# A change to a kernel

A Trainium2 kernel in raw Bass for eight cores. Each change is traced through the code before it is run; then its result is given, and at the end why.

## The inputs

From the reference program:

~~~python
D_MODEL = 2048
BATCH = 1
SEQ = 16384
DEPTH = 1
MIX_WIDTH = D_MODEL
CONV_WIDTH = D_MODEL // 2
ATTN_WIDTH = MIX_WIDTH - CONV_WIDTH
HEAD_DIM = 64
N_HEADS = ATTN_WIDTH // HEAD_DIM
N_KV_HEADS = 2
GQA_GROUP = N_HEADS // N_KV_HEADS
KV_WIDTH = N_KV_HEADS * HEAD_DIM
CONV_KERNEL = 31
WINDOW = 128
BLOCK = 128
ROPE_THETA = 500000.0
ROTARY_DIM = HEAD_DIM // 4
RMS_EPS = 1e-6
LN_EPS = 1e-5
NEG_INF = -1e30
SPLIT_SIZES = (ATTN_WIDTH, KV_WIDTH, KV_WIDTH, ATTN_WIDTH,
               CONV_WIDTH, CONV_WIDTH, CONV_WIDTH)
IN_COLS = sum(SPLIT_SIZES)
SPLIT_POINTS = tuple(int(v) for v in np.cumsum(SPLIT_SIZES)[:-1])
kernel_name = "hymba_conformer_swa_sink_hybrid"
def setup_inputs(seed: int = 0) -> dict:
    key = jax.random.key(seed)
    ks = jax.random.split(key, 16)
    f32 = jnp.float32
    x = jax.random.normal(ks[0], (BATCH, SEQ, D_MODEL), f32)
    positions = jnp.broadcast_to(jnp.arange(SEQ, dtype=jnp.int32), (BATCH, SEQ))
    pre_norm_g = 1.0 + 0.05 * jax.random.normal(ks[1], (DEPTH, D_MODEL), f32)
    w_in = jax.random.normal(ks[2], (DEPTH, D_MODEL, IN_COLS), f32) * D_MODEL ** -0.5
    b_in = 0.02 * jax.random.normal(ks[3], (DEPTH, IN_COLS), f32)
    sinks = jax.random.normal(ks[4], (DEPTH, N_HEADS), f32)
    w_dw = jax.random.normal(ks[5], (DEPTH, CONV_KERNEL, CONV_WIDTH), f32) * CONV_KERNEL ** -0.5
    b_dw = 0.02 * jax.random.normal(ks[6], (DEPTH, CONV_WIDTH), f32)
    conv_ln_g = 1.0 + 0.05 * jax.random.normal(ks[7], (DEPTH, CONV_WIDTH), f32)
    conv_ln_b = 0.02 * jax.random.normal(ks[8], (DEPTH, CONV_WIDTH), f32)
    w_pw = jax.random.normal(ks[9], (DEPTH, CONV_WIDTH, CONV_WIDTH), f32) * CONV_WIDTH ** -0.5
    b_pw = 0.02 * jax.random.normal(ks[10], (DEPTH, CONV_WIDTH), f32)
    w_out = jax.random.normal(ks[11], (DEPTH, MIX_WIDTH, D_MODEL), f32) * MIX_WIDTH ** -0.5
    b_out = 0.02 * jax.random.normal(ks[12], (DEPTH, D_MODEL), f32)
    post_norm_g = 1.0 + 0.05 * jax.random.normal(ks[13], (DEPTH, D_MODEL), f32)
    return {"x": x, "positions": positions, "pre_norm_g": pre_norm_g, "w_in": w_in, "b_in": b_in,
            "sinks": sinks, "w_dw": w_dw, "b_dw": b_dw, "conv_ln_g": conv_ln_g, "conv_ln_b": conv_ln_b,
            "w_pw": w_pw, "b_pw": b_pw, "w_out": w_out, "b_out": b_out, "post_norm_g": post_norm_g}
~~~

## The kernel

This version passes the check below. Parts that the changes do not touch are left out, as marked.

~~~python
import contextlib
import numpy as np
import concourse.bass as bass
import concourse.mybir as mybir
from concourse.bass_utils import run_bass_kernel_spmd
F32 = mybir.dt.float32
BF16 = mybir.dt.bfloat16
I32 = mybir.dt.int32
U8 = mybir.dt.uint8
U16 = mybir.dt.uint16
ALU = mybir.AluOpType
AF = mybir.ActivationFunctionType
SELF_SYNC = {'pe': False, 'act': True, 'dve': True, 'pool': True, 'sp': False}
# ... lines 14 to 30 left out
        self.waits = []
        self.marked = False
        self.dma = None
        self.rank = 0
        self.kn = None
class Ctx:
    ENGS = ('pe', 'act', 'dve', 'pool', 'sp')
# ... lines 38 to 57 left out
    def dsem(self, name):
        s = self.stack.enter_context(self.nc.semaphore("ds_" + name))
        d = _DSem(s, name)
        self.dsems.append(d)
        return d
# ... lines 63 to 65 left out
    def _flat(L):
        out = []
        for t in L:
            if isinstance(t, T):
                out.append(t)
# ... lines 71 to 73 left out
    def _emit(self, E, fn, R, W, dma=None, nowait=False, group=False):
        R = self._flat(R)
        W = self._flat(W)
        deps = []
        if not nowait:
            for t in R:
                if t.w is not None:
                    deps.append(t.w)
            for t in W:
                if t.w is not None:
                    deps.append(t.w)
# ... lines 85 to 88 left out
        for d in deps:
            if d[0] == 'eng':
                _, Fe, seq = d
# ... lines 92 to 97 left out
                op.waits.append(d)
# ... lines 99 to 102 left out
            else:
                _, ds, val = d
# ... lines 105 to 110 left out
                op.waits.append(d)
# ... lines 112 to 114 left out
        self.ops[E].append(op)
# ... lines 116 to 129 left out
    def op(self, E, fn, R=(), W=()):
        return self._emit(E, fn, R, W)
    def dma(self, E, out, in_, ds, R=(), W=(), nowait=False, group=False, **kw):
        return self._emit(E, lambda e: e.dma_start(out=out, in_=in_, **kw), R, W, dma=ds, nowait=nowait, group=group)
    def finish(self, out_sems):
        nc = self.nc
        op = _Op('sp', None, len(self.ops['sp']))
        for ds in out_sems:
            op.waits.append(('dma', ds, ds.count))
        self.ops['sp'].append(op)
# ... lines 140 to 173 left out
        with nc.Block() as block:
            block.tensor(replay('pe'))
            block.scalar(replay('act'))
            block.vector(replay('dve'))
            block.gpsimd(replay('pool'))
            block.sync(replay('sp'))
D = 2048
SEQ = 16384
NCORES = 8
TPC = SEQ // NCORES
HALO = 128
SUP = 1024
NSUP = TPC // SUP
NJ = SUP // 128
NTIL = TPC // 128 + 1
INC = 5376
RMS_EPS = 1e-6
LN_EPS = 1e-5
PI = float(np.pi)
BLK = 512
HW = 32 + SUP
C_BGLUV = 0
C_BGLUG = 8
C_BGC = 16
C_BGA = 24
C_BDW = 32
C_LNG = 40
C_LNB = 48
C_BPW = 56
C_SINK = 64
C_FLAG = 80
C_INVF = 81
C_ID = 89
NCA = C_ID + 128
C_MCUR = NCA
C_MPREV = C_MCUR + 128
C_MSEL = C_MPREV + 128
C_MADD = C_MSEL + 128
C_WDW = C_MADD + 128
C_EYE4 = C_WDW + 8 * 32
NCP = C_EYE4 + 32
class Buf:
    __slots__ = ("ap", "ts", "off", "nbytes")
    def __init__(self, ap, ts, off, nbytes):
        self.ap = ap
        self.ts = ts
        self.off = off
        self.nbytes = nbytes
# ... lines 222 to 234 stand in the diff
    nc = bass.Bass("TRN2", target_bir_lowering=False)
    x_ext = nc.dram_tensor("x_ext", [TPC + HALO, D], F32, kind="ExternalInput").ap()
    pos_t = nc.dram_tensor("pos_t", [128, NTIL], I32, kind="ExternalInput").ap()
    w_in = nc.dram_tensor("w_in", [128, 16 * INC], F32, kind="ExternalInput").ap()
    w_out = nc.dram_tensor("w_out", [128, 16 * D], F32, kind="ExternalInput").ap()
    w_pw = nc.dram_tensor("w_pw", [128, 8 * 1024], F32, kind="ExternalInput").ap()
    cpack_d = nc.dram_tensor("cpack", [128, NCP], F32, kind="ExternalInput").ap()
    gpre_d = nc.dram_tensor("gpre_bc", [128, D], F32, kind="ExternalInput").ap()
    gpost_d = nc.dram_tensor("gpost_bc", [128, D], F32, kind="ExternalInput").ap()
    bout_d = nc.dram_tensor("bout_bc", [128, D], F32, kind="ExternalInput").ap()
    bqkv_d = nc.dram_tensor("bqkv_bc", [128, 1280], F32, kind="ExternalInput").ap()
    out_d = nc.dram_tensor("out", [TPC, D], F32, kind="ExternalOutput").ap()
    def wv(src, col0, ncols, k0=0, nk=16, kt=16):
        return src[:, col0 * kt + k0 * ncols:col0 * kt + (k0 + nk) * ncols].rearrange("p (k n) -> p k n", n=ncols)
    cx = Ctx(nc)
    with cx:
        O_XT = 9216
        O_MIX = O_XT + 36864
        O_WB = O_MIX + 32768
        O_Y = O_WB + 32768
        O_Z = O_Y + 32768
        O_KV = O_Z + 16384
        O_CV = O_KV + 7168
        O_AT = O_CV + 17920
        ARENA = O_AT + 26624
        arena = cx.sb("arena", [128, ARENA], U8)
        BT = [T(f"blk{i}") for i in range(ARENA // BLK)]
        def mk(off, shape, dt):
            n = int(np.prod(shape))
            nb = n * _esz(dt)
            assert off % 4 == 0 and off + nb <= ARENA, (off, nb)
            ap = arena[:, off:off + nb].bitcast(dt)
            if len(shape) == 2:
                ap = ap.rearrange("p (a b) -> p a b", b=shape[1])
            elif len(shape) == 3:
                ap = ap.rearrange("p (a b c) -> p a b c", b=shape[1], c=shape[2])
            elif len(shape) == 4:
                ap = ap.rearrange("p (a b c d) -> p a b c d", b=shape[1], c=shape[2], d=shape[3])
            return Buf(ap, BT[off // BLK:(off + nb - 1) // BLK + 1], off, nb)
        class Bump:
            def __init__(self, start, end):
                self.p = start
                self.end = end
            def __call__(self, shape, dt, align=BLK):
                self.p = (self.p + align - 1) // align * align
                b = mk(self.p, shape, dt)
                self.p += b.nbytes
                assert self.p <= self.end, (self.p, self.end)
                return b
        bp = Bump(0, O_XT)
        def own(shape, dt, name):
            b_ = bp(shape, dt, align=32)
            return Buf(b_.ap, [T(name)], b_.off, b_.nbytes)
# ... lines 288 to 290 left out
        idn = own([128], BF16, "idn")
        nsink = own([16], F32, "nsink")
        bgh = own([8], F32, "bgh")
        ones_f = own([128], F32, "ones_f")
        cs = own([NTIL, 16], F32, "cs")
        smb = [own([8], F32, "sm%d" % i) for i in range(4)]
        sml = own([16], F32, "sml")
        smp = [own([8], F32, "smp%d" % i) for i in range(4)]
        tail = own([8, 32], BF16, "tail")
        kvt = own([3, 128], BF16, "kvt")
        ast = [{n: own([8], F32, n + str(i)) for n in ("nmx", "nm", "esi", "es", "rsum", "den", "rden")} for i in range(3)]
        cpack = [cpa, cpb_]
        class _CP:
            def __getitem__(self, key):
                c = key[1]
                if c.stop <= NCA:
                    return cpa.ap[:, c]
                return cpb_.ap[:, c.start - NCA:c.stop - NCA]
        cp = _CP()
        ident_bf = idn.ap
        mcur_bf = cst_bf.ap[:, 0, :]
        mprev_bf = cst_bf.ap[:, 1, :]
        msel_u = cst_bf.ap[:, 2, :].bitcast(U16)
        psum = cx.ps("psum", [128, 4096], F32)
        bank = [psum[:, i * 512:(i + 1) * 512] for i in range(8)]
        bank_bf = [b.bitcast(BF16) for b in bank]
        BK = [T(f"bk{i}") for i in range(8)]
        rot = {"list": list(range(8)), "i": 0}
        def nbank():
            L = rot["list"]
            b = L[rot["i"] % len(L)]
            rot["i"] += 1
            return b
        s_c = cx.dsem("const")
        s_c2 = cx.dsem("const2")
        s_c3 = cx.dsem("const3")
        s_wq = [cx.dsem("wq%d" % i) for i in range(4)]
        s_gpre = cx.dsem("gpre")
        s_bqkv = cx.dsem("bqkv")
        s_bkv = cx.dsem("bkv")
        s_gpost = cx.dsem("gpost")
        s_bout = cx.dsem("bout")
        s_x = [cx.dsem("x%d" % i) for i in range(5)]
        s_wb = [cx.dsem("wb0"), cx.dsem("wb1")]
        s_kvw = cx.dsem("kvw")
        s_kvw2 = cx.dsem("kvw2")
        s_wo = [cx.dsem("wo0"), cx.dsem("wo1")]
        s_o = [cx.dsem("o%d" % i) for i in range(3)]
        s_x4 = cx.dsem("xr4")
        s_ss = [cx.dsem("ss%d" % i) for i in range(2)]
        scr = nc.dram_tensor("scr", [2, 128, HW], BF16, kind="Internal").ap()
# ... lines 342 to 347 stand in the diff
        s_w3 = [cx.dsem("w3%d" % i) for i in range(2)]
        s_oq = [cx.dsem("oq%d" % i) for i in range(4)]
        XT0 = mk(O_XT, [16, 1152], BF16)
        XT1 = mk(O_XT, [16, 1024], BF16)
        class Pair:
            def __init__(self, name):
                self.a = T(name + "a")
                self.b = T(name + "b")
                self.ts = [self.a, self.b]
        xt_t = [[Pair(f"xt{s}_{j}") for j in range(9)] for s in range(2)]
        def xcol(s, j):
            return j * 128 if s == 0 else (j - 1) * 128
        MIX = mk(O_MIX, [16, SUP], BF16)
        mix_t = [[T(f"mx{k}_{j}") for j in range(NJ)] for k in range(16)]
        mixc = [mk(O_MIX + k * 2048, [SUP], BF16) for k in range(16)]
        WQ0 = mk(O_WB, [2, 16, 256], BF16).ap
        WBUF = [mk(O_WB + i * 16384, [16, 512], BF16) for i in range(2)]
        WO = [mk(O_Y + i * 16384, [16, 512], BF16) for i in range(2)]
        kT = mk(O_KV, [2, 1152], BF16)
        kT_t = [T(f"kt{j}") for j in range(9)]
        V = mk(O_KV + 4608, [9, 2, 64], BF16)
        V_t = [T(f"v{j}") for j in range(9)]
        yT = [[mk(O_Y + c * 4096 + h * 2048, [512], F32) for h in range(2)] for c in range(8)]
        zT = [mk(O_Z + c * 2048, [SUP], BF16) for c in range(8)]
        gateA = [mk(O_Z + c * 2048, [SUP], BF16) for c in range(8)]
        rs = mk(O_CV, [4, HW], BF16)
        hglu = [mk(O_CV + 8704 + i * 2560, [HW], BF16) for i in range(2)]
        diag = [mk(O_CV + 13824 + i * 2048, [8, 4, 32], BF16) for i in range(2)]
        pos_i = mk(O_CV, [NTIL], I32)
        pos_f = mk(O_CV + 512, [NTIL], F32)
        ang = mk(O_CV + 1024, [NTIL, 8], F32)
        rr_us = [mk(O_CV + o_, [NTIL, 8], F32) for o_ in (2048, 5120)]
        rr_k = mk(O_CV + 3072, [NTIL, 8], I32)
        rr_kf = mk(O_CV + 4096, [NTIL, 8], F32)
        C1 = 6.28125
        C2 = float(2 * np.pi - 6.28125)
        def rope_tables():
            cx.op('dve', lambda e: e.tensor_copy(out=pos_f.ap, in_=pos_i.ap), R=[pos_i], W=[pos_f])
            cx.op('dve', lambda e: e.tensor_tensor(
                out=ang.ap, in0=pos_f.ap.unsqueeze(2).broadcast_to([128, NTIL, 8]),
                in1=cp[:, C_INVF:C_INVF + 8].unsqueeze(1).broadcast_to([128, NTIL, 8]), op=ALU.mult),
                R=[pos_f, cpa], W=[ang])
            for which in range(2):
                rr_u = rr_us[which]
                shift = 0.25 if which == 0 else 0.0
                lo, hi = (-1.5 * PI, 0.5 * PI) if which == 0 else (-PI, PI)
                cx.op('dve', lambda e, shift=shift, rr_u=rr_u: e.tensor_scalar(
                    out=rr_u.ap, in0=ang.ap, scalar1=float(1.0 / (2 * np.pi)), scalar2=shift,
                    op0=ALU.mult, op1=ALU.add), R=[ang], W=[rr_u])
# ... lines 397 to 434 left out
        def wload(src, col0, R=()):
# ... lines 436 to 452 left out
        def p1_load(s, j, n, bufs, R=()):
# ... lines 454 to 457 left out
            cx.dma('sp', xb.ap, x_ext[row:row + 128, :], s_x[i], R=R, W=[xb] + extra)
        def p1_sq(s, j, n, bufs, junk=None):
            xs, xns, gp = bufs
            xb = xs[n % len(xs)]
            out = junk or xns[n % len(xns)]
            sm = smp[n % 4]
            extra = xt_t[0] if s == 1 and j == 1 else []
            cx.op('act', lambda e: e.activation(out=out.ap, in_=xb.ap, func=AF.Square, accum_out=sm.ap[:, 0:1]),
                  R=[xb], W=[out, sm] + extra)
            cx.op('act', lambda e: e.activation(out=sm.ap[:, 1:2], in_=sm.ap[:, 0:1], func=AF.Sqrt, scale=1.0 / D,
                                                bias=RMS_EPS), R=[sm], W=[sm])
        def p1_n(s, j, n, bufs):
            xs, xns, gp = bufs
            xb = xs[n % len(xs)]
            xn = xns[n % len(xns)]
            sm = smp[n % 4]
            rsb = sm.ap[:, 1:2]
            cx.op('dve', lambda e: e.reciprocal(out=rsb, in_=rsb), R=[sm], W=[sm])
            cx.op('dve', lambda e: e.scalar_tensor_tensor(
                out=xn.ap, in0=xb.ap, scalar=rsb, in1=gp.ap, op0=ALU.mult, op1=ALU.mult),
                R=[xb, sm, gp], W=[xn])
            return xn
        def p1_a(s, j, n, bufs):
            p1_sq(s, j, n, bufs)
            return p1_n(s, j, n, bufs)
        def p1_b(s, j, xn):
            bA, bB = nbank(), nbank()
            for k in range(16):
                bb = bA if k < 8 else bB
                cx.op('pe', lambda e, k=k, bb=bb: e.transpose(
                    out=bank_bf[bb][:, (k % 8) * 128:(k % 8 + 1) * 128],
                    in_=xn.ap[:, k * 128:(k + 1) * 128], identity=ident_bf),
                    R=[xn, idn], W=[BK[bb]])
            xv = (XT0 if s == 0 else XT1).ap
            c0 = xcol(s, j)
            extra = xt_t[0] if s == 1 and j == 1 else []
            cx.op('act', lambda e: e.copy(
                out=xv[:, 0:8, c0:c0 + 128],
                in_=bank_bf[bA].rearrange("p (k n) -> p k n", n=128)), R=[BK[bA]], W=[xt_t[s][j].a] + extra)
            cx.op('dve', lambda e: e.tensor_copy(
                out=xv[:, 8:16, c0:c0 + 128],
                in_=bank_bf[bB].rearrange("p (k n) -> p k n", n=128)), R=[BK[bB]], W=[xt_t[s][j].b] + extra)
        out_t = [T("out%d" % i) for i in range(NSUP * NJ)]
        nxt = {}
        def superblock(s):
            row0 = s * SUP
            xv = (XT0 if s == 0 else XT1).ap
            xts = xt_t[s]
            def xh(j, k):
                return xts[j].a if k < 8 else xts[j].b
            at = Bump(O_CV, O_AT)
# ... lines 509 to 515 stand in the diff
            rk2 = [at([2, 2, 8], F32) for _ in range(2)]
            if s == 0:
                KVW = mk(O_Z, [16, 256], BF16)
                kvh = [mk(O_Z + 4096 * h, [8, 256], BF16) for h in range(2)]
                bq = mk(O_Z + 8192, [1024], F32)
                bkv = mk(O_Z + 12288, [256], F32)
            else:
                KVW = mk(O_Z, [16, 256], BF16)
                kvh = [KVW, KVW]
                bq = mk(O_XT + 32768, [1024], F32)
                bkv = at([256], F32)
            def rope(src3, dst3, H, jg, r1, r2, RS_, RD_, E='dve', P='act'):
                u = src3[:, :, 0:16].rearrange("p h (t e) -> p h t e", e=8)
                cosb = cs.ap[:, jg, 0:8].unsqueeze(1).unsqueeze(1).broadcast_to([128, H, 2, 8])
                sinb = cs.ap[:, jg, 8:16].unsqueeze(1).unsqueeze(1).broadcast_to([128, H, 2, 8])
                a1 = r1.ap[:, 0:H, :, :]
                a2 = r2.ap[:, 0:H, :, :]
                cx.op(E, lambda e: e.tensor_tensor(out=a1, in0=u, in1=cosb, op=ALU.mult), R=[cs] + RS_, W=[r1])
                cx.op(E, lambda e: e.tensor_tensor(out=a2, in0=u, in1=sinb, op=ALU.mult), R=[cs] + RS_, W=[r2])
                cx.op(E, lambda e: e.tensor_tensor(out=dst3[:, :, 0:8], in0=a1[:, :, 0, :], in1=a2[:, :, 1, :],
                                                       op=ALU.subtract), R=[r1, r2], W=RD_)
                cx.op(E, lambda e: e.tensor_tensor(out=dst3[:, :, 8:16], in0=a1[:, :, 1, :], in1=a2[:, :, 0, :],
                                                       op=ALU.add), R=[r1, r2], W=RD_)
                if P is None:
                    return
                if P == 'act':
                    cx.op('act', lambda e: e.copy(out=dst3[:, :, 16:64], in_=src3[:, :, 16:64]), R=RS_, W=RD_)
                else:
                    cx.op(P, lambda e: e.tensor_copy(out=dst3[:, :, 16:64], in_=src3[:, :, 16:64]), R=RS_, W=RD_)
            cnt = {"kv": 0, "q": 0}
            def kv_a(j):
                n = cnt["kv"]
                cnt["kv"] += 1
                kf, kb, r1, r2 = kvf[n % 3], kb2[n % 3], rk1[n % 2], rk2[n % 2]
                c0 = xcol(s, j)
                b = nbank()
                for k in range(16):
                    cx.op('pe', lambda e, k=k: e.matmul(
                        out=bank[b][:, 0:256], lhsT=xv[:, k, c0:c0 + 128], rhs=KVW.ap[:, k, :],
                        start=(k == 0), stop=(k == 15)), R=[kvh[k // 8], xh(j, k)], W=[BK[b]])
                cx.op('dve', lambda e: e.tensor_tensor(out=kf.ap, in0=bank[b][:, 0:256], in1=bkv.ap,
                                                       op=ALU.add), R=[BK[b], bkv], W=[kf])
                rope(kf.ap[:, 0:128].rearrange("p (h d) -> p h d", d=64), kb.ap[:, :, 0, :], 2, s * 8 + j, r1, r2, [kf], [kb])
                cx.op('dve', lambda e: e.tensor_copy(out=kb.ap[:, :, 1, :], in_=kb.ap[:, :, 0, :]), R=[kb], W=[kb])
                cx.op('dve', lambda e: e.tensor_copy(
                    out=V.ap[:, j, :, :], in_=kf.ap[:, 128:256].rearrange("p (h d) -> p h d", d=64)),
                    R=[kf], W=[V_t[j]])
                return kb
            def kv_b(j, kb):
                bt = nbank()
                for g in range(2):
                    cx.op('pe', lambda e, g=g: e.transpose(
                        out=bank_bf[bt][:, g * 128:(g + 1) * 128], in_=kb.ap[:, g, :, :].rearrange("p a d -> p (a d)"),
                        identity=ident_bf), R=[kb, idn], W=[BK[bt]])
                cx.op('act', lambda e: e.copy(
                    out=kT.ap[:, :, j * 128:(j + 1) * 128],
                    in_=bank_bf[bt][:, 0:256].rearrange("p (g n) -> p g n", n=128)), R=[BK[bt]], W=[kT_t[j]])
            def q_h(b, j, wp, h):
                c0 = xcol(s, j)
                for k in range(16):
                    cx.op('pe', lambda e, k=k: e.matmul(
                        out=bank[b][:, h * 256:(h + 1) * 256], lhsT=xv[:, k, c0:c0 + 128], rhs=WQ0[:, h, k, :],
                        start=(k == 0), stop=(k == 15)), R=[wp[h][k // 8], xh(j, k)], W=[BK[b]])
# ... lines 579 to 585 stand in the diff
                    for k in range(16):
                        if g == 0:
                            cx.op('pe', lambda e, k=k: e.matmul(
                                out=bank[b].rearrange("p (h n) -> p h n", h=2), lhsT=xv[:, k, c0:c0 + 128], rhs=WQ0[:, :, k, :],
                                start=(k == 0), stop=(k == 15)), R=[wq[0][k // 8], wq[1][k // 8], xh(j, k)], W=[BK[b]])
                        else:
                            cx.op('pe', lambda e, k=k: e.matmul(
                                out=bank[b], lhsT=xv[:, k, c0:c0 + 128], rhs=wq.ap[:, k, :],
                                start=(k == 0), stop=(k == 15)), R=[wq, xh(j, k)], W=[BK[b]])
                cx.op('dve', lambda e: e.tensor_tensor(
                    out=f.ap, in0=bank[b], in1=bq.ap[:, g * 512:(g + 1) * 512], op=ALU.add),
                    R=[BK[b], bq], W=[f])
# ... lines 598 to 603 stand in the diff
                    cx.op('pe', lambda e, t=t: e.transpose(
                        out=bank_bf[bt][:, t * 128:(t + 1) * 128], in_=b_.ap[:, t * 128:(t + 1) * 128],
                        identity=ident_bf), R=[b_, idn], W=[BK[bt]])
                cx.op('act', lambda e: e.copy(
                    out=MIX.ap[:, 4 * g:4 * g + 4, (j - 1) * 128:j * 128],
                    in_=bank_bf[bt][:, 0:512].rearrange("p (t n) -> p t n", n=128)),
                    R=[BK[bt]], W=[mix_t[4 * g + t][j - 1] for t in range(4)])
            lag = []
            def later(f, depth=2):
                lag.append(f)
                while len(lag) > depth - 1:
                    lag.pop(0)()
            def drain():
                while lag:
                    lag.pop(0)()
            rot["list"] = list(range(8))
            if s == 0:
                bufs = p1_bufs(0)
                gp = bufs[2]
                grow = mk(O_AT, [D], F32)
                wslot["n"] = 1
                wq0 = [[mk(O_WB + h * 8192 + q * 4096, [8, 256], BF16) for q in range(2)] for h in range(2)]
                wq0f = wq0[0] + wq0[1]
                cx.dma('sp', grow.ap[0:1, :], gpre_d[0:1, :], s_gpre, W=[grow], nowait=True)
                p1_load(0, 1, 0, bufs)
                cx.dma('sp', pos_i.ap, pos_t, s_c2, W=[pos_i], nowait=True)
                cx.dma('sp', cpa.ap, cpack_d[:, 0:NCA], s_c, W=[cpa], nowait=True)
                order = [1, 2, 3, 4, 5, 6, 7, 8, 0]
                for n in (1, 2):
                    p1_load(0, order[n], n, bufs)
                cx.dma('sp', bkv.ap, bqkv_d[:, 1024:1280], s_bkv, W=[bkv])
                p1_load(0, order[3], 3, bufs)
                for h, sem in ((0, s_kvw), (1, s_kvw2)):
                    cx.dma('pool', kvh[h].ap, wv(w_in, 1024, 256, 8 * h, 8), sem, R=[bufs[0][0]], W=[kvh[h]])
                for i in range(4):
                    cx.dma('pool', wq0f[i].ap, wv(w_in, 256 * (i // 2), 256, 8 * (i % 2), 8), s_wq[i], W=[wq0f[i]])
                p1_load(0, order[4], 4, bufs, R=[wq0f[2]])
                cx.dma('sp', bq.ap, bqkv_d[:, 0:1024], s_bqkv, W=[bq])
                onesr = mk(O_AT + 8192, [128], F32)
                cx.op('dve', lambda e: e.memset(onesr.ap, 1.0), W=[onesr])
                cx.op('act', lambda e: e.activation(out=smp[3].ap[:, 0:1], in_=onesr.ap[:, 0:1], func=AF.Sqrt),
                      R=[onesr], W=[smp[3]])
                cx.op('dve', lambda e: e.tensor_copy(out=idn.ap, in_=cp[:, C_ID:C_ID + 128]), R=[cpa], W=[idn])
                gpq = [mk(gp.off + n * 2048, [512], F32) for n in range(4)]
                for n in range(4):
                    cx.op('pe', lambda e, n=n: e.matmul(
                        out=bank[n], lhsT=onesr.ap[0:1, :], rhs=grow.ap[0:1, n * 512:(n + 1) * 512],
                        start=True, stop=True), R=[onesr, grow], W=[BK[n]])
                rope_tables()
# ... lines 653 to 656 left out
                free = [4, 5, 6, 7, 0, 1, 2, 3]
                own_b, xns, kvb, qbb = {}, {}, {}, {}
                xv0 = XT0.ap
                def f_SQ(n):
                    p1_sq(0, order[n], n, bufs, junk)
                def f_SIN(n):
                    rope_sin()
                def f_N(n):
                    xns[n] = p1_n(0, order[n], n, bufs)
                    if n + 5 < 9:
                        p1_load(0, order[n + 5], n + 5, bufs)
                    if n == 3:
                        cx.dma('sp', cpb_.ap, cpack_d[:, NCA:NCP], s_c3, W=[cpb_])
                def f_B(n):
                    bs = own_b['B', n] = [free.pop(0), free.pop(0)]
                    for k in range(16):
                        bb = bs[k // 8]
                        cx.op('pe', lambda e, k=k, bb=bb: e.transpose(
                            out=bank_bf[bb][:, (k % 8) * 128:(k % 8 + 1) * 128],
                            in_=xns[n].ap[:, k * 128:(k + 1) * 128], identity=ident_bf),
                            R=[xns[n], idn], W=[BK[bb]])
                def f_E(n, h):
                    b = own_b['B', n][h]
                    c0 = xcol(0, order[n])
                    o_ = xv0[:, 8 * h:8 * h + 8, c0:c0 + 128]
                    i_ = bank_bf[b].rearrange("p (k n) -> p k n", n=128)
                    if h == 0:
                        cx.op('act', lambda e: e.copy(out=o_, in_=i_), R=[BK[b]], W=[xts[order[n]].a])
                    else:
                        cx.op('dve', lambda e: e.tensor_copy(out=o_, in_=i_), R=[BK[b]], W=[xts[order[n]].b])
                    free.append(b)
# ... lines 688 to 691 left out
                def f_KV(n):
                    j = order[n]
                    c0 = xcol(0, j)
                    b = own_b['KV', n] = free.pop(0)
                    for k in range(16):
                        cx.op('pe', lambda e, k=k: e.matmul(
                            out=bank[b][:, 0:256], lhsT=xv0[:, k, c0:c0 + 128], rhs=KVW.ap[:, k, :],
                            start=(k == 0), stop=(k == 15)), R=[kvh[k // 8], xh(j, k)], W=[BK[b]])
                def f_K1(n):
                    b = own_b['KV', n]
                    kf, kb, r1, r2 = kvf[n % 3], kb2[n % 3], rk1[n % 2], rk2[n % 2]
                    cx.op('dve', lambda e: e.tensor_tensor(out=kf.ap, in0=bank[b][:, 0:256], in1=bkv.ap,
                                                           op=ALU.add), R=[BK[b], bkv], W=[kf])
                    free.append(b)
                    rope(kf.ap[:, 0:128].rearrange("p (h d) -> p h d", d=64), kb.ap[:, :, 0, :], 2, order[n], r1, r2,
                         [kf], [kb], 'dve', None)
                def f_K2(n):
                    kf, kb = kvf[n % 3], kb2[n % 3]
                    cx.op('act', lambda e: e.copy(
                        out=kb.ap[:, :, 0, 16:64],
                        in_=kf.ap[:, 0:128].rearrange("p (h d) -> p h d", d=64)[:, :, 16:64]), R=[kf], W=[kb])
                def f_K3(n):
                    j = order[n]
                    kf, kb = kvf[n % 3], kb2[n % 3]
                    cx.op('dve', lambda e: e.tensor_copy(out=kb.ap[:, :, 1, :], in_=kb.ap[:, :, 0, :]), R=[kb], W=[kb])
                    cx.op('dve', lambda e: e.tensor_copy(
                        out=V.ap[:, j, :, :], in_=kf.ap[:, 128:256].rearrange("p (h d) -> p h d", d=64)),
                        R=[kf], W=[V_t[j]])
                def f_KT(n):
                    kb = kb2[n % 3]
                    b = own_b['KT', n] = free.pop(0)
                    for g in range(2):
                        cx.op('pe', lambda e, g=g: e.transpose(
                            out=bank_bf[b][:, g * 128:(g + 1) * 128], in_=kb.ap[:, g, :, :].rearrange("p a d -> p (a d)"),
                            identity=ident_bf), R=[kb, idn], W=[BK[b]])
                def f_KE(n):
                    j = order[n]
                    b = own_b['KT', n]
                    cx.op('act', lambda e: e.copy(
                        out=kT.ap[:, :, j * 128:(j + 1) * 128],
                        in_=bank_bf[b][:, 0:256].rearrange("p (g n) -> p g n", n=128)), R=[BK[b]], W=[kT_t[j]])
                    free.append(b)
                def f_QA(n):
                    own_b['Q', n] = free.pop(0)
                    q_h(own_b['Q', n], order[n], wq0, 0)
                def f_QB(n):
                    q_h(own_b['Q', n], order[n], wq0, 1)
                def f_QF(n):
                    b, f = own_b['Q', n], qf[n % 2]
                    cx.op('dve', lambda e: e.tensor_tensor(out=f.ap, in0=bank[b], in1=bq.ap[:, 0:512], op=ALU.add),
# ... lines 742 to 771 stand in the diff
                        steps[name](int(n))
                play(SEQ_A)
                wq1 = wq[0]
                late_consts()
                cnt["q"] = 8
                rot["i"] = 0
            else:
                wq0, wq1 = nxt["wq"]
                for j in range(1, 9):
                    b_ = q_a(0, j, wq0)
                    later(lambda j=j, b_=b_: q_b(0, j, b_))
                cx.dma('sp', bkv.ap, bqkv_d[:, 1024:1280], s_bkv, W=[bkv])
                cx.op('act', lambda e: e.copy(out=kT.ap[:, :, 0:128], in_=kvt.ap[:, 0:2, :]), R=[kvt], W=[kT] + kT_t)
                cx.op('dve', lambda e: e.tensor_copy(out=V.ap[:, 0, :, :], in_=kvt.ap[:, 2, :].rearrange("p (g d) -> p g d", d=64)),
                      R=[kvt], W=[V] + V_t)
                for j in range(1, 9):
                    kb = kv_a(j)
                    later(lambda j=j, kb=kb: kv_b(j, kb))
            wga = [wload(w_in, 1280), None]
            for j in range(1, 9):
# ... lines 792 to 798 stand in the diff
                    b = nbank()
                    c0 = xcol(s, 1) + t2 * 512
                    for k in range(16):
                        cx.op('pe', lambda e, k=k, b=b, c0=c0, c=c: e.matmul(
                            out=bank[b], lhsT=wga[c // 4].ap[:, k, (c % 4) * 128:(c % 4 + 1) * 128],
                            rhs=xv[:, k, c0:c0 + 512], start=(k == 0), stop=(k == 15)),
                            R=[wga[c // 4]] + xts[1 + 4 * t2:5 + 4 * t2], W=[BK[b]])
                    cx.op('act', lambda e, b=b, t2=t2, c=c: e.activation(
                        out=gateA[c].ap[:, t2 * 512:(t2 + 1) * 512], in_=bank[b], func=AF.Silu,
                        bias=cp[:, C_BGA + c:C_BGA + c + 1]), R=[BK[b], cpa], W=[gateA[c]])
                    drain()
                if c == 3:
                    wgl = [wload(w_in, 2304), None, None, None]
            wgl[1] = wload(w_in, 2304 + 512)
            eb = [mk(O_AT + i * 4096, [8, 128], F32) for i in range(2)]
            pn = [mk(O_AT + 8192 + i * 2048, [8, 128], BF16) for i in range(2)]
            ptb = mk(O_AT + 12288, [8, 128], BF16)
            ptc = [mk(O_AT + o_, [8, 128], BF16) for o_ in (14336, 24576)]
            ub = [mk(O_AT + 16384 + i * 2048, [512], F32) for i in range(2)]
            vb = [mk(O_AT + 20480 + i * 2048, [512], F32) for i in range(2)]
            ysum = [mk(O_MIX + 24576 + i * 2048, [512], F32) for i in range(2)]
            qsum = [mk(O_MIX + 28672 + i * 2048, [512], F32) for i in range(2)]
            sq = [mk(O_MIX + 20480 + i * 2048, [512], F32) for i in range(2)]
            mixhi = [t for k in range(8, 16) for t in mix_t[k]]
            rot["list"] = [0, 1, 3]
            if s == 0:
                GRP = [(96, 0, 352), (448, 352, 352), (800, 704, 352)]
            else:
                GRP = [(0, 32, 352), (352, 384, 352), (704, 736, 320)]
            cnt["glu"] = 0
            cnt["y"] = 0
            def glu_group(c, gi):
                ue = 2 * c + gi // 2 if gi != 1 else None
                st, h0, n = GRP[gi]
                wbuf = wgl[c // 2]
                o = (c % 2) * 256
                hg = hglu[c % 2]
                t_lo = (st // 128) if s == 0 else 1 + st // 128
                t_hi = ((st + n - 1) // 128) if s == 0 else 1 + (st + n - 1) // 128
                RX = xts[t_lo:t_hi + 1]
                u = ub[cnt["glu"] % 2]
                v = vb[cnt["glu"] % 2]
                cnt["glu"] += 1
                bv = nbank()
                for k in range(16):
                    cx.op('pe', lambda e, k=k: e.matmul(
                        out=bank[bv][:, 0:n], lhsT=wbuf.ap[:, k, o:o + 128],
                        rhs=xv[:, k, st:st + n], start=(k == 0), stop=(k == 15)), R=[wbuf.h[k // 8]] + RX, W=[BK[bv]])
                cx.op('act', lambda e: e.activation(
# ... lines 848 to 880 left out
            def conv_store(c):
                cx.dma('sp', scr[c % 2], hglu[c % 2].ap, s_ss[c % 2], R=[hglu[c % 2]], W=[scr_t[c % 2]])
            def conv_shuffle(c):
                for i in range(4):
                    cx.dma('sp', rs.ap[32 * i:32 * (i + 1), :, 0:HW - i],
# ... lines 886 to 916 left out
            def att_s(ui):
                g, j = units[ui]
                st = ast[ui % 3]
                for t in range(4):
                    for eh in range(2):
                        b = 4 + 2 * eh + t // 2
                        cx.op('pe', lambda e, b=b, eh=eh, t=t: e.matmul(
                            out=bank[b][:, (t % 2) * 256:(t % 2) * 256 + 256],
                            lhsT=MIX.ap[64 * eh:64 * eh + 64, 4 * g + t, (j - 1) * 128:j * 128],
                            rhs=kT.ap[64 * eh:64 * eh + 64, g, (j - 1) * 128:(j + 1) * 128],
                            start=True, stop=True, tile_position=(64 * eh, 0)),
                            R=[kT_t[j - 1], kT_t[j], mix_t[4 * g + t][j - 1]], W=[BK[b]])
# ... lines 929 to 964 left out
            def att_d(ui):
                pu, pc = pn[ui % 2], ptc[ui % 2]
                cx.dma('sp', pc.ap, pu.ap.rearrange("p h k -> p (h k)"), s_pt[ui % 2], R=[pu], W=[pc], transpose=True)
# ... lines 968 to 973 left out
            def att_o(ui):
# ... lines 975 to 986 left out
                cx.op('dve', lambda e: e.tensor_tensor(
                    out=MIX.ap[:, 4 * g:4 * g + 4, (j - 1) * 128:j * 128],
                    in0=bank[OB].rearrange("p (t q) -> p t q", q=128), in1=arena_gate(g, j), op=ALU.mult),
                    R=[BK[OB]] + gateA[4 * g:4 * g + 4], W=[mix_t[4 * g + t][j - 1] for t in range(4)])
# ... lines 991 to 1005 left out
            for c in range(8):
# ... lines 1007 to 1029 left out
                if c < (NJ if s + 1 < NSUP else NJ - 1):
                    r0 = row0 + c * 128
                    cx.dma('sp', out_d[r0:r0 + 128, :], x_ext[r0 + HALO:r0 + HALO + 128, :], s_cp, W=[out_t[s * NJ + c]],
# ... lines 1033 to 1060 left out
            mean_sb = [lnb([512], F32) for _ in range(2)]
            rstd_sb = [lnb([512], F32) for _ in range(2)]
            tln = [lnb([512], F32) for _ in range(4)]
# ... lines 1064 to 1071 left out
            for t2 in range(2):
                cx.op('act', lambda e, t2=t2: e.copy(out=mean_sb[t2].ap, in_=bank[4 + t2]),
# ... lines 1074 to 1116 left out
            for c2 in range(8):
                for t2 in range(2):
# ... lines 1119 to 1125 left out
                    cx.op('dve', lambda e, b=b, c2=c2, msl=msl: e.scalar_tensor_tensor(
                        out=msl, in0=bank[b], scalar=cp[:, C_BPW + c2:C_BPW + c2 + 1], in1=msl,
                        op0=ALU.add, op1=ALU.mult),
                        R=[BK[b], mixc[8 + c2], cpa], W=[mixc[8 + c2]] + mix_t[8 + c2][4 * t2:4 * t2 + 4])
                if c2 % 4 == 3:
                    w3.append(wload_half(w_out, 1536, c2 // 4, 16, s_w3))
# ... lines 1132 to 1137 left out
            if more:
                yf.append(mk(O_AT + 16384, [D], F32))
# ... lines 1140 to 1143 left out
            cx.dma('sp', bout.ap, bout_d, s_bout, W=[bout])
            cx.dma('sp', gpost.ap, gpost_d, s_gpost, W=[gpost])
            def o_mm(j, n):
                b = nbank()
                y = yf[y_of[j]]
                for k in range(16):
                    cx.op('pe', lambda e, k=k: e.matmul(
                        out=bank[b], lhsT=MIX.ap[:, k, j * 128:(j + 1) * 128], rhs=wo[n][k][0].ap[:, wo[n][k][1], :],
                        start=(k == 0), stop=(k == 15)), R=[wo[n][k][0], mix_t[k][j]], W=[BK[b]])
# ... lines 1153 to 1155 left out
            def o_load(j):
                r_in = row0 + HALO + j * 128
                xr = xr_of[j]
                cx.dma('sp', xr.ap, x_ext[r_in:r_in + 128, :], s_x4, W=[xr])
            def o_fin(j):
# ... lines 1161 to 1165 left out
                cx.op('act', lambda e: e.activation(
                    out=MIX.ap[:, :, j * 128:(j + 1) * 128], in_=y.ap.rearrange("p (k n) -> p k n", n=128), func=AF.Square,
                    accum_out=ssb), R=[y], W=[sm] + [mix_t[k][j] for k in range(16)])
# ... lines 1169 to 1174 left out
            def o_last(j):
# ... lines 1176 to 1181 left out
                for n in range(4):
                    b = nbank()
                    for k in range(16):
                        cx.op('pe', lambda e, k=k, b=b, n=n: e.matmul(
                            out=bank[b], lhsT=MIX.ap[:, k, j * 128:(j + 1) * 128], rhs=wo[n][k][0].ap[:, wo[n][k][1], :],
                            start=(k == 0), stop=(k == 15)), R=[wo[n][k][0], mix_t[k][j]], W=[BK[b]])
# ... lines 1188 to 1201 left out
                for n in range(4):
# ... lines 1203 to 1205 left out
                    cx.dma('sp', out_d[r_out:r_out + 128, n * 512:(n + 1) * 512], zq[n].ap, s_oq[n], R=[zq[n]])
            if more:
                bufs = p1_bufs(1)
                cx.dma('sp', bufs[2].ap, gpre_d, s_gpre, R=[w2], W=[bufs[2]])
# ... lines 1210 to 1216 left out
            def p1_step(t):
                if not more or t > 8:
                    return
                p1_b(1, t, pend.pop(t))
# ... lines 1221 to 1226 left out
            def o_call(j, n):
# ... lines 1228 to 1234 left out
                if k in PB:
                    t = 1 + PB.index(k)
                    p1_step(t)
                    if t == 8:
                        cx.dma('sp', bq1.ap, bqkv_d[:, 0:1024], s_bqkv, W=[bq1])
# ... lines 1240 to 1251 left out
            if more:
# ... lines 1253 to 1264 left out
                nxt["wq"].append(wload(w_in, 512))
# ... lines 1266 to 1282 left out
def _host_inputs(x, positions, pre_norm_g, w_in, b_in, sinks, w_dw, b_dw, conv_ln_g, conv_ln_b,
# ... lines 1284 to 1295 left out
    def chunks(w, sizes):
        kt = w.shape[0] // 128
        parts, c0 = [], 0
        for n in sizes:
            parts.append(w[:, c0:c0 + n].reshape(kt, 128, n).transpose(1, 0, 2).reshape(128, kt * n))
# ... lines 1301 to 1337 left out
    for c in range(NCORES):
# ... lines 1339 to 1347 left out
        cpk = cpack.copy()
# ... lines 1349 to 1351 left out
        in_maps.append({
# ... lines 1353 to 1365 left out
~~~

## The check

Each version is built for the chip and then run in the instruction-level simulator with its race detector on. The run must end, and the outputs must be finite and agree with the reference within bounds. A version can fail by a data race, a semaphore race, a deadlock, NaN or inf, wrong values, a read of memory that it has not written, or a refusal by the build. The simulator fills memory that was never written with NaN and refuses most reads of bytes that still belong to an earlier tile.

## Change 1, to the kernel above

~~~diff
--- before.py
+++ after.py
@@ -222,13 +222,12 @@
 def _esz(dt):
     return 2 if dt in (BF16, U16) else (1 if dt == U8 else 4)
 SEQ_A = """
-SQ.0 SQ.1 N.0 N.1 B.0 SQ.2 Eb.0 B.1 Ea.0 SIN.0 N.2 Ea.1 Eb.1 B.2 Ea.2 Eb.2 SQ.3 KV.0 N.3 KV.1 KV.2
-K1.0 K1.1 K2.0 B.3 Ea.3 K1.2 QA.0 K2.1 Eb.3 K2.2 QA.1 K3.0 K3.1 K3.2 KT.0 KT.1 KE.0 KT.2 QA.2 KE.1
-KE.2 QA.3 KV.3 QB.0 K1.3 SQ.4 QB.1 QF.0 K2.3 QR.0 N.4 QB.2 QF.1 SQ.5 B.4 QT.0 QE.0 QR.1 QF.2 K3.3
-QB.3 Eb.4 Ea.4 N.5 QR.2 KT.3 QA.4 QT.1 QE.1 KE.3 SQ.6 QF.3 B.5 QT.2 QR.3 QB.4 Eb.5 Ea.5 N.6 QE.2
-QT.3 SQ.7 QA.5 QF.4 B.6 QR.4 QE.3 N.7 QB.5 Ea.6 SQ.8 QT.4 Eb.6 B.7 QF.5 QA.6 Ea.7 QR.5 Eb.7 N.8 QE.4
-QB.6 QT.5 QF.6 QE.5 B.8 QR.6 QA.7 Ea.8 Eb.8 QT.6 QE.6 QB.7 KV.4 QF.7 QR.7 KV.5 K1.4 K2.4 K3.4 QT.7
-KV.6 QE.7 K1.5 K2.5 KT.4 K3.5 KE.4 KV.7 K1.6 K2.6 KT.5 K1.7 KE.5 KV.8 K3.6 K2.7 K3.7 K1.8
+SQ.0 SQ.1 N.0 N.1 B.0 SQ.2 Eb.0 B.1 Ea.0 SIN.0 N.2 Ea.1 Eb.1 B.2 Ea.2 Eb.2 SQ.3 KV.0 N.3 KV.1 KV.2 K1.0 K1.1
+K2.0 B.3 Ea.3 K1.2 QA.0 K2.1 Eb.3 K2.2 QA.1 K3.0 K3.1 K3.2 KT.0 KT.1 KE.0 KT.2 QA.2 KE.1 KE.2 QA.3 KV.3 QB.0
+K1.3 SQ.4 QB.1 QF.0 K2.3 QR.0 QT.0 N.4 QB.2 QF.1 SQ.5 B.4 QR.1 QT.1 QF.2 K3.3 QB.3 Eb.4 Ea.4 N.5 QR.2 QT.2
+KT.3 QA.4 KE.3 SQ.6 QF.3 B.5 QR.3 QT.3 QB.4 Eb.5 Ea.5 N.6 SQ.7 QA.5 QF.4 B.6 QR.4 QT.4 N.7 QB.5 Ea.6 SQ.8 Eb.6
+B.7 QF.5 QA.6 Ea.7 QR.5 QT.5 Eb.7 N.8 QB.6 QF.6 B.8 QR.6 QT.6 QA.7 Ea.8 Eb.8 QB.7 KV.4 QF.7 QR.7 QT.7 KV.5
+K1.4 K2.4 K3.4 KV.6 K1.5 K2.5 KT.4 K3.5 KE.4 KV.7 K1.6 K2.6 KT.5 K1.7 KE.5 KV.8 K3.6 K2.7 K3.7 K1.8
 """
 SEQ_B = ("KT.6 KE.6 KT.7 KE.7 K2.8 K3.8", "KT.8 KE.8")
 def build_program():
@@ -342,6 +341,7 @@
         scr_t = [T("scr%d" % i) for i in range(2)]
         s_pt = [cx.dsem("pt%d" % i) for i in range(2)]
         s_rs = cx.dsem("rs")
+        s_qt = [cx.dsem("qt%d" % i) for i in range(2)]
         s_wh = [[cx.dsem("wh%d%d" % (i, h)) for h in range(2)] for i in range(2)]
         s_cp = cx.dsem("cp")
         s_pw = [cx.dsem("pw%d" % i) for i in range(2)]
@@ -509,7 +509,8 @@
             qf = [at([512], F32) for _ in range(2)]
             kvf = [at([256], F32) for _ in range(3)]
             kb2 = [at([2, 2, 64], BF16) for _ in range(3)]
-            qb = [at([512], BF16) for _ in range(2)]
+            NQ = 4 if s == 0 else 2
+            qb = [at([512], BF16) for _ in range(NQ)]
             rt1 = [at([8, 2, 8], F32) for _ in range(2)]
             rt2 = [at([8, 2, 8], F32) for _ in range(2)]
             rk1 = [at([2, 2, 8], F32) for _ in range(2)]
@@ -579,7 +580,7 @@
             def q_a(g, j, wq, done=None, E='dve'):
                 n = cnt["q"]
                 cnt["q"] += 1
-                f, b_, r1, r2 = qf[n % 2], qb[n % 2], rt1[n % 2], rt2[n % 2]
+                f, b_, r1, r2 = qf[n % 2], qb[n % NQ], rt1[n % 2], rt2[n % 2]
                 c0 = xcol(s, j)
                 b = nbank() if done is None else done
                 if done is None:
@@ -598,6 +599,9 @@
                 rope(f.ap.rearrange("p (h d) -> p h d", d=64), b_.ap.rearrange("p (h d) -> p h d", d=64),
                      8, s * 8 + j, r1, r2, [f], [b_], E, 'pool' if E == 'pool' else 'dve')
                 return b_
+            def q_d(g, j, b_):
+                cx.dma('sp', MIX.ap[:, 4 * g:4 * g + 4, (j - 1) * 128:j * 128], b_.ap, s_qt[j % 2], R=[b_],
+                       W=[mix_t[4 * g + t][j - 1] for t in range(4)], transpose=True)
             def q_b(g, j, b_):
                 bt = nbank()
                 for t in range(4):
@@ -742,30 +746,17 @@
                           R=[BK[b], bq], W=[f])
                     free.append(b)
                 def f_QR(n):
-                    f, b_ = qf[n % 2], qb[n % 2]
+                    f, b_ = qf[n % 2], qb[n % NQ]
                     rope(f.ap.rearrange("p (h d) -> p h d", d=64), b_.ap.rearrange("p (h d) -> p h d", d=64),
                          8, order[n], rt1[n % 2], rt2[n % 2], [f], [b_], 'pool', 'pool')
                     if n == 3:
                         wq.append(wload(w_in, 512))
                 def f_QT(n):
-                    b_ = qb[n % 2]
-                    b = own_b['QT', n] = free.pop(0)
-                    for t in range(4):
-                        cx.op('pe', lambda e, t=t: e.transpose(
-                            out=bank_bf[b][:, t * 128:(t + 1) * 128], in_=b_.ap[:, t * 128:(t + 1) * 128],
-                            identity=ident_bf), R=[b_, idn], W=[BK[b]])
-                def f_QE(n):
-                    j = order[n]
-                    b = own_b['QT', n]
-                    cx.op('act', lambda e: e.copy(
-                        out=MIX.ap[:, 0:4, (j - 1) * 128:j * 128],
-                        in_=bank_bf[b][:, 0:512].rearrange("p (t n) -> p t n", n=128)),
-                        R=[BK[b]], W=[mix_t[t][j - 1] for t in range(4)])
-                    free.append(b)
+                    q_d(0, order[n], qb[n % NQ])
                 wq = []
                 steps = {"SQ": f_SQ, "SIN": f_SIN, "N": f_N, "B": f_B, "Ea": f_Ea, "Eb": f_Eb, "KV": f_KV, "K1": f_K1,
                          "K2": f_K2, "K3": f_K3, "KT": f_KT, "KE": f_KE, "QA": f_QA, "QB": f_QB, "QF": f_QF, "QR": f_QR,
-                         "QT": f_QT, "QE": f_QE}
+                         "QT": f_QT}
                 def play(text):
                     for tok in text.split():
                         name, n = tok.split(".")
@@ -792,7 +783,10 @@
                 b_ = q_a(1, j, wq1)
                 if s == 0 and j < 3:
                     play(SEQ_B[j - 1])
-                later(lambda j=j, b_=b_: q_b(1, j, b_))
+                if s == 0:
+                    q_d(1, j, b_)
+                else:
+                    later(lambda j=j, b_=b_: q_b(1, j, b_))
             wga[1] = wload(w_in, 1792)
             for c in range(8):
                 for t2 in range(2):
~~~

### Trace

1. The hunks in order.
 - `SEQ_A` is re-ordered, all `QE` tokens go, and each `QT.n` now follows `QR.n` on the list.
 - `s_qt` adds two DMA semaphores.
 - `NQ = 4 if s == 0 else 2` sizes the `qb` ring inside the bump region from O_CV to O_AT.
 - `q_a` and `f_QR` index `qb[n % NQ]`.
 - `q_d` adds a transposing DMA on sp from `qb` to MIX chunks 4g..4g+3, on `s_qt[j % 2]`.
 - `f_QT` becomes `q_d(0, order[n], ...)`, while `f_QE` and its bank disappear.
 - The second q loop uses `q_d(1, j, b_)` for s = 0 and keeps the PE path for s = 1.

2. Space of the bump region, 17920 bytes.
 - qf takes 2 x 2048 = 4096, kvf 3 x 1024 reaches 7168, and kb2 3 x 512 reaches 8704.
 - qb 4 x 1024 reaches 12800, rt1 2 x 512 reaches 13824, and rt2 reaches 14848.
 - rk1 and rk2 hold 128 bytes each at 512 alignment. They start at 14848, 15360, 15872 and 16384, so the end is 16512, within 17920.
 - For s = 1, NQ is 2 and the layout is the old one with `bkv` behind it. The build assert holds.

3. Do the moved rt/rk buffers meet other users of O_CV? The rope table buffers end at 5120 + 544 = 5664, below qb. `hglu` and `diag` cover 8704 to 17920 but are written in the later conv phase. All are `mk` buffers whose tokens are the 512-byte blocks `BT[...]`, so conv writes wait for the qb readers, the DMAs included. Closed by the `mk` return line.

4. Bank list under the new `SEQ_A`, as counts of free banks from 8.
 - B.0 6, Eb.0 7, B.1 5, Ea.0 6, Ea.1/Eb.1 8, B.2 6, Ea.2/Eb.2 8, KV.0-2 5, K1.0/K1.1 7, B.3 5, Ea.3 6, K1.2 7, QA.0 6, Eb.3 7, QA.1 6.
 - KT.0/KT.1 4, KE.0 5, KT.2 4, QA.2 3, KE.1/KE.2 5, QA.3 4, KV.3 3, K1.3 4, QF.0 5, QF.1 6, B.4 4.
 - From there the count stays between 5 and 8: B.8 leaves 6, QA.7 5, KV.4 6, and the end after K1.8 is 8.
 - No pop meets an empty list. `SEQ_B` then pops and returns as before, and bank reuse is ordered by `BK[b]`.

5. Are all tokens present and in dependency order?
 - SQ, N, B, Ea, Eb and KV occur for 0 to 8, and QA, QB, QF, QR and QT for 0 to 7.
 - QA.4 follows Ea.4 and Eb.4, QA.6 follows Ea.6 and Eb.6, and QA.7 follows Eb.7. KV.8 follows Ea.8 and Eb.8. Each QF.n follows QB.n, including QB.3 before QF.3.
 - The qf ring of two: QR.0 precedes QF.2, QR.1 precedes QF.3, and QR.5 precedes QF.7.
 - The kvf/kb rings of three: K3.0 and KT.0 precede K1.3, K3.3 and KT.3 precede K1.6, KT.4 precedes K1.7, and KT.5 and K3.5 precede K1.8.
 - The xs ring: N.3 loads 8 before SQ.8. The smp ring: N.4 precedes SQ.8. B.n precedes N.(n+1) from n = 1 on, so xn is not replaced early.

6. Values of `q_d`. `att_d` moves [128, 1024] into [128, 8, 128] with `transpose=True`, each 128-column chunk transposed. Here qb [128, 512] goes to a [128, 4, 128] slice, so MIX[p, 4g+t, (j-1)*128+n] = qb[n, t*128+p]. The deleted PE path put chunk t of qb, transposed, in the same place. For n = 0, j = 1 the columns are 0..127; for n = 7, j = 8 they are 896..1023. j is never 0, because QT stops at 7.

7. Legality. The Trainium skill's DMA page demands HWDGE, an SBUF destination, a 2-byte dtype, partitions a multiple of 16 and 32-byte alignment. The queue is sp, MIX is bf16 in SBUF, there are 128 partitions, and column offsets are multiples of 256 bytes from O_MIX, a multiple of 512. The destination has a step of 2048 bytes between chunks, where `att_d` was contiguous. The skill does not say that such a step is barred; partition stepping stays in dim 0.

8. Could two transposing streams overlap? The skill says streams from different queues corrupt each other. `q_d` and `att_d` are both issued from sp, one stream. The pool DMAs shown are plain casts. Closed.

9. Data ordering of qb. `q_d` has R=[b_], so it waits for the last pool write of QR.n, or the last dve write of `q_a`. QR.4 has W=[qb[0]] and must wait for the reading DMA of QT.0. `q_a` starts at n = 8, takes qb[0], and waits for DMA n = 4. DMA readers are recorded in the same way for `conv_store` on hglu and `att_d` on pn. MIX readers in `att_s` list `mix_t[4 * g + t][j - 1]`, whose writer is now the DMA. No printed line loses an order.

10. The removed path went PE, then ACT, then MIX, with `mix_t` as its only MIX token. Does the DMA reach MIX before an earlier user of those bytes is done? For g = 0 the old copy wrote chunks 0..3 mid-stream too. For g = 1 the DMA waits for dve work issued after N.8, which itself waited for SQ.8 and the load. The p1 buffer addresses are left out; the printed chain covers the late case.

11. Semaphore sharing. n = 0 and n = 2 (j = 1, 3) both use `s_qt[1]`, with four buffers, so the qb and MIX tokens do not order DMA 2 after DMA 0. The skill warns that two DMAs in flight on one semaphore let a wait pass early. QR.4 waits for count 16 of DMA 0, so the question is whether DMA 2 may have begun. The deciding lines of `_emit` (85-88, 105-129) are left out. The printed signature has `group=False` as default, beside `nowait`, which indicates that an ordinary DMA chains on its own semaphore and that a group opts out. `q_d` uses the default. This remains the open point.

12. Deadlock. sp now waits for pool's QR.n before later `p1_load` calls. Every tracked wait points to an operation emitted earlier, and each engine replays in emission order, so no cycle can form. `wload` at QR.3 waits on earlier readers only.

13. Weighing. Space, banks, rings, values and queue legality close. The riskiest new access is the four-deep qb ring on two semaphores. It closes through the default `group=False` path of `_emit`, if that chains as its signature suggests; otherwise a semaphore race would come first. The strided transpose destination is a lesser doubt. A pass is the forecast, with moderate confidence.

Verdict before the run: it passes the check (chance of passing: 69 in 100).

### Result

The version failed with a semaphore race.

~~~text
SemaphoreRace: Pool (I-9745) waits for semaphore $138 ds_qt1 >= 16, which can be met by SP (I-10017) (incremented it to 16) and also by SP (I-10021) (incremented it to 32): on hardware the wait may pass after either.
~~~

## Trying a fix

Step 11 found this fault. The Pool wait `ds_qt1 >= 16` is QR.4's write of `qb[0]`. SP I-10017 is QT.0 (j = 1), I-10021 is QT.2 (j = 3), and `s_qt[j % 2]` joins them. Each of the four buffers needs its own semaphore.

~~~diff
--- before.py
+++ after.py
@@ -342,5 +342,5 @@
         s_pt = [cx.dsem("pt%d" % i) for i in range(2)]
         s_rs = cx.dsem("rs")
-        s_qt = [cx.dsem("qt%d" % i) for i in range(2)]
+        s_qt = [cx.dsem("qt%d" % i) for i in range(4)]
         s_wh = [[cx.dsem("wh%d%d" % (i, h)) for h in range(2)] for i in range(2)]
         s_cp = cx.dsem("cp")
@@ -601,5 +601,5 @@
                 return b_
             def q_d(g, j, b_):
-                cx.dma('sp', MIX.ap[:, 4 * g:4 * g + 4, (j - 1) * 128:j * 128], b_.ap, s_qt[j % 2], R=[b_],
+                cx.dma('sp', MIX.ap[:, 4 * g:4 * g + 4, (j - 1) * 128:j * 128], b_.ap, s_qt[j % 4], R=[b_],
                        W=[mix_t[4 * g + t][j - 1] for t in range(4)], transpose=True)
             def q_b(g, j, b_):
~~~

Both loops have n = j - 1 modulo 4, so `j % 4` names one `qb` slot. The next DMA on a semaphore then follows a Pool or DVE write that waited for the previous one, which also covers the later waits of `att_s`. Each semaphore reaches 64, and two more fit. The values of the strided transpose and the left-out buffer addresses under MIX remain untested; they are the main doubt, so a pass is likely but not sure. Chance of passing: 77 in 100.

The patched version passed the check.

The run confirms that one semaphore per `qb` slot removes the race, and it shows no second fault; the patched version was not run on a chip. The patch cures the fault: a semaphore recurs only with its buffer, behind the write that waited for the earlier DMA. It adds no dependency and gives up nothing of the change. Both q loops of the s = 0 superblock go through `q_d`, and s = 1 keeps the PE path, so no other printed place needs mending. The strided transpose destination passed with it.

## Why change 1 failed

The settled rule decides the case: where DMAs share a semaphore, an increment that a `>=` wait did not count is safe only when it is ordered after that wait or after the increments that the wait counted. `SEQ_A` issues `QT.2` before `QR.4`, and the R and W of `QT.2` do not order it after `QT.0`. Before the change PE read `qb`, so no DMA semaphore stood behind its reuse.

A chip could be harmed. The Trainium skill's DMA page says that with two DMAs in flight on one semaphore, early engine completions of the later can fill the count. Pool could then overwrite `qb[0]` while `QT.0` still reads it.

The trace in hindsight. Step 11 found the right pair and wait, and even the skill's warning, then went wrong on "which indicates that an ordinary DMA chains on its own semaphore". That chaining was inferred from the name `group=False`; no printed line adds such a wait. The printed part of `_emit` takes dependencies from R and W only, and the step had already said that these do not order the two DMAs.

The printed code showed the convention. `att_d` pairs `pn[ui % 2]` with `s_pt[ui % 2]`, and `conv_store` pairs `hglu[c % 2]` with `s_ss[c % 2]`: one semaphore per buffer slot. `q_d` had four slots for two semaphores. Step 13 then let the guess carry the pass.

Steps 2 and 4 recount correctly, and step 9's order on the buffers is right as far as tokens go; it failed only through the shared count. The strided transpose destination doubted in steps 7 and 13 also stands in the patched version.

To carry over. When a change deepens a buffer ring that DMAs read or write, compare the ring's depth with the number of completion semaphores rotated over it. Two DMAs may share a semaphore if the later one's increments are ordered after the wait for the first, or after the first one's own increments. If nothing gives either order, a wait for the first that either can meet is a race.
